# Two-layer encoder: retention, attention, memory attention and product-key experts

A Trainium2 kernel in Tile, and a series of changes to it. Each change is traced through the code, then its result is given.

Each layer runs `mix` (retention and attention heads), then a memory-attention tail for each pair of 128-token blocks, then a product-key expert stage. The tails are generators that `ORDER` interleaves, and the last eight projection steps of `t1` are traced beside `dense.ahead` and the routing steps. For the first `ND` tokens `Dense` evaluates every expert block: `down` multiplies into a `pj` bank, `gelu` writes `ca` and `cb` tiles, `gated` applies the routing gates read back from `Gd`, and `up` accumulates in PSUM banks. The last token block gathers its selected expert rows by indirect DMA. Tile makes the semaphores, and the slots of each tag, taken in code order and freed after the last reader, bound how far the work overlaps.

## The inputs

The reference program's inputs, by name, type and shape:

~~~text
x: float32 [1, 512, 1024]
mem: float32 [1, 256, 1024]
norm_mix: float32 [2, 1024]
w_in: float32 [2, 1024, 3584]
ret_decay_logit: float32 [2, 2, 8]
ret_norm_gain: float32 [2, 512]
att_norm_gain: float32 [2, 512]
w_out: float32 [2, 1024, 1024]
norm_mem: float32 [2, 1024]
norm_mem_kv: float32 [2, 1024]
w_mem_q: float32 [2, 1024, 1024]
w_mem_kv: float32 [2, 1024, 2048]
w_mem_o: float32 [2, 1024, 1024]
norm_ffn: float32 [2, 1024]
peer_w_query: float32 [2, 1024, 2048]
peer_sub_keys: float32 [2, 2, 128, 128]
peer_expert_down: float32 [2, 16384, 1024]
peer_expert_up: float32 [2, 16384, 1024]
norm_final: float32 [1024]
~~~

## The kernel

This version passes the check below.

~~~python
import math
from contextlib import ExitStack
import concourse.bass as bass
import concourse.tile as tile
from concourse import mybir
from concourse._compat import with_exitstack
F32 = mybir.dt.float32
F32R = mybir.dt.float32r
BF = mybir.dt.bfloat16
F16 = mybir.dt.float16
I32 = mybir.dt.int32
U32 = mybir.dt.uint32
U16 = mybir.dt.uint16
AF = mybir.ActivationFunctionType
OP = mybir.AluOpType
AX = mybir.AxisListType.X
PSUM = bass.MemoryType.PSUM
DRAM = bass.MemoryType.DRAM
D = 1024
S = 512
L = 2
NB = 4
KT = 8
MEM = 256
NK = 128
NE = NK * NK
SLOTS = 128
HD = 64
EPS = 1e-6
WREL = 896
SIZES = [16, 8, 5, 4, 3, 2, 2, 2]
NCAND = 50
GSC = 4096.0
ND = 384
TB = 16
OB = 8
GI = 8
QB = 3
CB = 10
LAG = 24
LAG0 = 16
EMIT = (3,) * 8
TCK = {"schedule_with_timeline_sim": True}
RB = 3
CA = 6
ORDER = "0" * 11 + "10" + "1111" + "0" * 8 + "1" * 7
DP = (0, 0, 0, 0, 1, 1, 1, 1)
BANKS = ("s", "s"), ("t", "t"), ("o", "g")
A4 = 3
B2 = 3
WR = 4
KH = 7
AH = 5
NOW = 1
FP = ((0, 0, 0), (0, 1, 1))
GA = 1
GSTEP = 2
SIDE = 262
class Kernel:
    def __init__(self, ctx, tc, a, out):
        self.ctx, self.tc, self.nc, self.a, self.out = ctx, tc, tc.nc, a, out
    def pool(self, st, name, bufs=1, space=None, side=None):
        kw = {"reuse_waits": "tile"} if space is None else {"space": space}
        if side:
            kw["side"] = side
        return st.enter_context(self.tc.tile_pool(name=name, bufs=bufs, **kw))
    def bcast_rows(self, dst, src, offset, n):
        ap = bass.AP(tensor=src.tensor, offset=src.offset + offset, ap=[[0, 128], [1, n]])
        self.nc.sync.dma_start(dst, ap)
    def rstd(self, pool, ss, n, width):
        nc = self.nc
        v = pool.tile([128, width], F32, name="rs_v", bufs=2)
        nc.vector.tensor_scalar(v, ss, 1.0 / n, EPS, op0=OP.mult, op1=OP.add)
        yi = pool.tile([128, width], I32, name="rs_y", bufs=2)
        nc.vector.tensor_scalar(yi, v.bitcast(I32), 1, None, op0=OP.arith_shift_right)
        nc.vector.tensor_scalar(yi, yi, -1.0, 1597463007.0, op0=OP.mult, op1=OP.add)
        y = yi.bitcast(F32)
        b = pool.tile([128, width], F32, name="rs_b", bufs=2)
        for _ in range(3):
            nc.vector.tensor_mul(b, y, y)
            nc.vector.scalar_tensor_tensor(b, b, -0.5, v, op0=OP.mult, op1=OP.mult)
            nc.vector.scalar_tensor_tensor(y, b, 1.5, y, op0=OP.add, op1=OP.mult)
        return y
    def norm_rows(self, pool, xs, gain, keep=None, tag=("nr_h", 2)):
        nc = self.nc
        for i, x in enumerate(xs):
            h = (keep or {}).get(i)
            if h is None:
                h = pool.tile([128, D], F32, name=tag[0], bufs=tag[1])
            ss = pool.tile([128, 1], F32, name="nr_ss", bufs=2)
            nc.scalar.activation(h, x, AF.Square, accum_out=ss)
            r = self.rstd(pool, ss, D, 1)
            nc.vector.scalar_tensor_tensor(h, x, r, gain, op0=OP.mult, op1=OP.mult)
            yield i, h
    def split(self, hi, lo, src):
        self.nc.scalar.activation(hi, src, AF.Copy)
        self.nc.vector.tensor_sub(lo, src, hi)
    def to_T(self, h, out, col, out2=None, col2=0):
        nc = self.nc
        for g in range(2):
            pt = self.ps.tile([128, 4, 128], F32, name="t", bufs=2)
            for k in range(4):
                kk = 4 * g + k
                nc.tensor.transpose(pt[:, k, :], h[:, kk * 128:(kk + 1) * 128], self.ident)
            self.parts(out, (slice(4 * g, 4 * g + 4), slice(col, col + 128)), pt)
            if out2:
                self.parts(out2, (slice(4 * g, 4 * g + 4), slice(col2, col2 + 128)), pt)
    def parts(self, out, at, src):
        o = [t[:, at[0], at[1]] for t in out]
        if len(o) == 2:
            self.split(*o, src)
        else:
            self.nc.scalar.activation(o[0], src, AF.Copy)
    def wload(self, src):
        raw = self.wp.tile([128, D], F32, name="w_raw", bufs=WR)
        self.nc.sync.dma_start(raw if len(src.shape) == 2 else raw.rearrange("p (a b) -> p a b", a=src.shape[1]), src)
        return raw
    def wsplit(self, src, pool=None):
        raw = self.wload(src)
        hi = (pool or self.wp).tile([128, D], F32R, name="w_hi", bufs=2 if pool else 3)
        lo = (pool or self.wp).tile([128, D], F32R, name="w_lo", bufs=2 if pool else 3)
        self.split(hi, lo, raw)
        return hi, lo
    def weights(self, w, c0, full):
        for g in range(2):
            src = w[g * 512:(g + 1) * 512, c0:c0 + 256].rearrange("(k p) c -> p k c", p=128)
            parts = (self.wload(src),) if full else self.wsplit(src)
            yield [t.rearrange("p (k c) -> p k c", k=4) for t in parts]
    def proj_T(self, *args):
        for _ in self.proj_T_steps(*args):
            pass
    def proj_N(self, *args):
        for _ in self.proj_N_steps(*args):
            pass
    def proj_T_steps(self, w, c0, ncols, hT, T, evac):
        nc = self.nc
        pairs = ((0, 0), (0, 1), (1, 0)) if len(hT) == 2 else ((0, 0),)
        for u in range(ncols // 256):
            wt = list(self.weights(w, c0 + u * 256, len(hT) == 1))
            for s in range(2):
                ps = self.ps.tile([128, 512], F32, name="pj", bufs=2)
                for k in range(KT):
                    for x, y in pairs:
                        nc.tensor.matmul(ps[:, :T], wt[k // 4][x][:, k % 4, s * 128:(s + 1) * 128], hT[y][:, k, :T],
                                         start=(k == 0 and x == y), stop=(k == KT - 1 and (x, y) == pairs[-1]))
                evac(u * 2 + s, ps[:, :T])
            yield
    def proj_N_steps(self, w, c0, ncols, hT, blocks, evac):
        nc = self.nc
        pairs = ((0, 0), (0, 1), (1, 0)) if len(hT) == 2 else ((0, 0),)
        for u in range(ncols // 256):
            wt = list(self.weights(w, c0 + u * 256, len(hT) == 1))
            for i in range(blocks):
                ps = self.ps.tile([128, 512], F32, name="pj", bufs=2)
                ts = slice(i * 128, (i + 1) * 128)
                for k in range(KT):
                    for x, y in pairs:
                        nc.tensor.matmul(ps[:, :256], hT[x][:, k, ts], wt[k // 4][y][:, k % 4, :],
                                         start=(k == 0 and x == y), stop=(k == KT - 1 and (x, y) == pairs[-1]))
                evac(i, u * 256, ps[:, :256])
            yield
    def setup(self):
        nc, a = self.nc, self.a
        c = self.consts = self.pool(self.ctx, "consts")
        self.xpool = self.pool(self.ctx, "xres")
        self.wp = self.pool(self.ctx, "wts")
        self.ps = self.pool(self.ctx, "psum", space=PSUM)
        self.ident = c.tile([128, 128], F32, name="ident")
        self.iota_r = c.tile([128, NK, OB], F16, name="iota_r")
        self.iota_c = c.tile([128, NCAND, 16], F16, name="iota_c")
        with ExitStack() as st:
            t = self.pool(st, "setup", side="right")
            jp = t.tile([128, 128], I32, name="jp", bufs=2)
            nc.gpsimd.iota(jp, pattern=[[1, 128]], base=0, channel_multiplier=-1)
            nc.vector.tensor_scalar(self.ident, jp, 0.0, None, op0=OP.is_equal)
            jp = t.tile([128, 128], I32, name="jp", bufs=2)
            nc.gpsimd.iota(jp, pattern=[[1, 128]], base=0, channel_multiplier=0)
            iota = t.tile([128, 128], F32, name="iota")
            nc.vector.tensor_copy(iota, jp)
            nc.vector.tensor_copy(self.iota_r, iota[:, :, None].to_broadcast([128, NK, OB]))
            nc.vector.tensor_copy(self.iota_c, iota[:, :NCAND, None].to_broadcast([128, NCAND, 16]))
        self.x = []
        for b in range(NB):
            t = self.xpool.tile([128, D], F32, name=f"x{b}")
            nc.sync.dma_start(t, a["x"][0, b * 128:(b + 1) * 128, :])
            self.x.append(t)
    def log_gamma(self, pool, l):
        nc = self.nc
        z = pool.tile([128, 16], F32, name="lg_z")
        self.bcast_rows(z, self.a["ret_decay_logit"], l * 16, 16)
        n = pool.tile([128, 16], F32, name="lg_n")
        nc.vector.tensor_scalar(n, z, -1.0, None, op0=OP.mult)
        nc.vector.tensor_tensor(n, z, n, op=OP.min)
        e = pool.tile([128, 16], F32, name="lg_e")
        nc.scalar.activation(e, n, AF.Exp)
        s = pool.tile([128, 16], F32, name="lg_s")
        nc.vector.tensor_scalar(s, e, 2.0, None, op0=OP.add)
        nc.vector.reciprocal(s, s)
        nc.vector.tensor_mul(s, s, e)
        s2 = pool.tile([128, 16], F32, name="lg_s2")
        nc.vector.tensor_mul(s2, s, s)
        p = pool.tile([128, 16], F32, name="lg_p")
        nc.vector.memset(p, 1.0 / 17.0)
        for m in range(15, 0, -2):
            nc.vector.tensor_mul(p, p, s2)
            nc.vector.tensor_scalar(p, p, 1.0 / m, None, op0=OP.add)
        nc.vector.scalar_tensor_tensor(p, p, -2.0, s, op0=OP.mult, op1=OP.mult)
        lg = pool.tile([128, 16], F32, name="lg")
        nc.vector.scalar_tensor_tensor(lg, z, 0.0, p, op0=OP.min, op1=OP.add)
        return lg
    def q_stack(self, sb, p, scale):
        nc = self.nc
        q = sb.tile([128, 2, S], F32R, name="Q", bufs=QB)
        lo = sb.tile([128, S], F32R, name="qlo", bufs=2)
        for j in range(2):
            r = slice(64 * j, 64 * j + 64)
            nc.scalar.activation(q[r, j, :], p[r, :], AF.Copy, scale=scale)
            nc.vector.scalar_tensor_tensor(lo[r, :], p[r, :], scale, q[r, j, :], op0=OP.mult, op1=OP.subtract)
            o = slice(64 - 64 * j, 128 - 64 * j)
            nc.scalar.dma_start(q[o, j, :].bitcast(F32), lo[r, :].bitcast(F32))
        return q
    def k_stack(self, sb, p, scale):
        nc = self.nc
        hi = sb.tile([128, 2, S], F32R, name="K1", bufs=QB)
        lo = sb.tile([128, 2, S], F32R, name="K2", bufs=QB)
        for j in range(2):
            r = slice(64 * j, 64 * j + 64)
            o = slice(64 - 64 * j, 128 - 64 * j)
            nc.scalar.activation(hi[r, j, :], p[r, :], AF.Copy, scale=scale)
            nc.scalar.dma_start(hi[o, j, :].bitcast(F32), hi[r, j, :].bitcast(F32))
            nc.vector.scalar_tensor_tensor(lo[r, j, :], p[r, :], scale, hi[r, j, :], op0=OP.mult, op1=OP.subtract)
            nc.scalar.dma_start(lo[o, j, :].bitcast(F32), lo[r, j, :].bitcast(F32))
        return hi, lo
    def heads(self, sb, w, cq, ck, hT, sq, sk):
        for u in range(2):
            qs, ks = [], []
            self.proj_T(w, cq + u * 256, 256, hT, S, lambda ct, p: qs.append(self.q_stack(sb, p, sq)))
            self.proj_T(w, ck + u * 256, 256, hT, S, lambda ct, p: ks.append(self.k_stack(sb, p, sk)))
            for c in range(2):
                for j in range(2):
                    yield 4 * u + 2 * c + j, qs[c][:, j, :], [k[:, j, :] for k in ks[c]]
    def norm_heads(self, sb, cat, gain, g, silu=None):
        nc = self.nc
        c = slice(256 * g, 256 * g + 256)
        v = cat[:, :, c]
        sq = sb.tile([128, NB, 256], F32, name="nr_h", bufs=2)
        nc.scalar.activation(sq, v, AF.Square)
        ss = sb.tile([128, 16], F32, name="hss", bufs=2)
        nc.vector.reduce_sum(ss, sq.rearrange("p b (h d) -> p (b h) d", d=HD), axis=AX)
        r = self.rstd(sb, ss, HD, 16)
        nc.vector.tensor_mul(sq.rearrange("p b (h d) -> p b h d", d=HD), v.rearrange("p b (h d) -> p b h d", d=HD),
                             r.rearrange("p (b h) -> p b h", b=NB)[:, :, :, None].to_broadcast([128, NB, 4, HD]))
        if silu is not None:
            nc.vector.tensor_mul(sq, sq, silu[:, :, c])
        nc.vector.tensor_mul(v, sq, gain[:, None, c].to_broadcast([128, NB, 256]))
    def mix(self, l, kvp):
        nc, a, ps = self.nc, self.a, self.ps
        with ExitStack() as st:
            early = ExitStack()
            ea = self.pool(early, "early")
            sb = self.pool(st, "late", side="right")
            lg = self.log_gamma(sb, l)
            relp = ea.tile([128, WREL], F16, name="relp")
            nc.sync.dma_start(relp, a["relpos"])
            reln = ea.tile([128, WREL], F16, name="reln")
            nc.sync.dma_start(reln, a["relneg"])
            gain = sb.tile([128, D], F32, name="gain")
            self.bcast_rows(gain, a["norm_mix"], l * D, D)
            hT = (sb.tile([128, KT, S], F32R, name="T_hi"), sb.tile([128, KT, S], F32R, name="T_lo"))
            for b, h in self.norm_rows(sb, self.x, gain):
                self.to_T(h, hT, b * 128)
            w = a["w_in"][l]
            def N_out(c0, silu=False):
                t = ea.tile([128, NB, 512], F32, name="rv", bufs=2)
                def evac(i, c, p):
                    o = t[:, i, c:c + 256]
                    if silu:
                        nc.scalar.activation(o, p, AF.Exp, scale=-1.0)
                        nc.vector.tensor_scalar(o, o, 1.0, None, op0=OP.add)
                        nc.vector.reciprocal(o, o)
                        nc.vector.tensor_mul(o, p, o)
                    else:
                        nc.scalar.activation(o, p, AF.Copy)
                self.proj_N(w, c0, 512, hT, NB, evac)
                return t
            rv = N_out(1024)
            cat = sb.tile([128, NB, D], F32, name="cat")
            for h, q, ks in self.heads(ea, w, 0, 512, hT, 1.0, HD ** -0.5):
                dm = ea.tile([128, WREL], F32, name="dm", bufs=2)
                nc.vector.tensor_scalar(dm, relp, lg[:, h:h + 1], None, op0=OP.mult)
                nc.vector.scalar_tensor_tensor(dm, reln, lg[:, 8 + h:9 + h], dm, op0=OP.mult, op1=OP.add)
                nc.scalar.activation(dm, dm, AF.Exp)
                pts = []
                for kb in range(NB):
                    s = ps.tile([128, 512], F32, name="s", bufs=2)
                    for i in range(2):
                        nc.tensor.matmul(s, ks[i][:, kb * 128:(kb + 1) * 128], q, start=(i == 0), stop=(i == 1))
                    pt = ea.tile([128, 512], F32, name="pt", bufs=5)
                    o = 384 - 128 * kb
                    nc.vector.tensor_mul(pt, s, dm[:, o:o + 512])
                    pts.append(pt)
                po = ps.tile([128, NB, HD], F32, name="og"[h % 2])
                for qb in range(NB):
                    for kb in range(NB):
                        nc.tensor.matmul(po[:, qb, :], pts[kb][:, qb * 128:(qb + 1) * 128],
                                         rv[:, kb, h * HD:(h + 1) * HD], start=(kb == 0), stop=(kb == NB - 1))
                nc.scalar.activation(cat[:, :, h * HD:(h + 1) * HD], po, AF.Copy)
            gcat = sb.tile([128, D], F32, name="gain")
            self.bcast_rows(gcat[:, :512], a["ret_norm_gain"], l * 512, 512)
            self.bcast_rows(gcat[:, 512:], a["att_norm_gain"], l * 512, 512)
            silu = N_out(1536, True)
            for g in range(2):
                self.norm_heads(sb, cat, gcat, g, silu)
            av = N_out(3072)
            den = sb.tile([128, 8, NB], F32, name="den")
            rden = sb.tile([128, 8, NB], F32, name="rden")
            for h, q, ks in self.heads(ea, w, 2048, 2560, hT, HD ** -0.5, 1.0):
                if h == KH:
                    kT = self.mem_norm(l, sb)
                bias = ea.tile([128, WREL], F32, name="dm", bufs=2)
                nc.sync.dma_start(bias, a["att_bias"][h])
                po = ps.tile([128, NB, HD], F32, name="og"[h % 2])
                for qb in range(NB):
                    s = ps.tile([128, 512], F32, name="s", bufs=2)
                    for i in range(2):
                        nc.tensor.matmul(s, q[:, qb * 128:(qb + 1) * 128], ks[i], start=(i == 0), stop=(i == 1))
                    p = ea.tile([128, 512], F32, name="p", bufs=3)
                    m = ea.tile([128, 2], F32, name="m", bufs=4)
                    o = 384 - 128 * qb
                    nc.vector.tensor_tensor_reduce(p, s, bias[:, o:o + 512], 1.0, -3e38, OP.add, OP.max, m[:, 0:1])
                    nc.vector.tensor_scalar(m[:, 1:2], m[:, 0:1], -1.0, None, op0=OP.mult)
                    nc.scalar.activation(p, p, AF.Exp, bias=m[:, 1:2], accum_out=den[:, h, qb:qb + 1])
                    tp = ps.tile([128, 4, 128], F32, name="t", bufs=2)
                    for kb in range(NB):
                        nc.tensor.transpose(tp[:, kb, :], p[:, kb * 128:(kb + 1) * 128], self.ident)
                    pt = ea.tile([128, 4, 128], F32, name="pt", bufs=5)
                    if qb % 2:
                        nc.scalar.activation(pt, tp, AF.Copy)
                    else:
                        nc.vector.tensor_copy(pt, tp)
                    for kb in range(NB):
                        nc.tensor.matmul(po[:, qb, :], pt[:, kb, :], av[:, kb, h * HD:(h + 1) * HD],
                                         start=(kb == 0), stop=(kb == NB - 1))
                nc.vector.reciprocal(rden[:, h, :], den[:, h, :])
                nc.vector.tensor_mul(cat[:, :, 512 + h * HD:512 + (h + 1) * HD], po,
                                     rden[:, h, :, None].to_broadcast([128, NB, HD]))
                if h % 4 == 3:
                    self.norm_heads(sb, cat, gcat, 2 + h // 4)
            early.close()
            kv = self.mem_kv(l, self.pool(kvp, "kv"), kT)
            next(kv)
            cst = ExitStack()
            cp = self.pool(cst, "ct")
            cT = (cp.tile([128, KT, S], F32R, name="C_hi"), cp.tile([128, KT, S], F32R, name="C_lo"))
            for k in range(KT):
                pt = ps.tile([128, NB, 128], F32, name="t", bufs=2)
                for b in range(NB):
                    nc.tensor.transpose(pt[:, b, :], cat[:, b, k * 128:(k + 1) * 128], self.ident)
                self.split(cT[0][:, k, :], cT[1][:, k, :], pt.rearrange("p b t -> p (b t)"))
            def ev_x(i, c, p):
                nc.vector.tensor_add(self.x[i][:, c:c + 256], p, self.x[i][:, c:c + 256])
            self.proj_N(a["w_out"][l], 0, D, cT, NB, ev_x)
            for _ in kv:
                pass
            cst.close()
    def mem_norm(self, l, sb):
        nc, a = self.nc, self.a
        kT = sb.tile([128, KT, S], F32R, name="T_hi")
        kT = (kT[:, :, :MEM], kT[:, :, MEM:])
        t = sb.tile([128, 4, D], F32, name="T_lo")
        self.bcast_rows(t[:, 3, :], a["norm_mem_kv"], l * D, D)
        for i in range(2):
            x = t[:, i, :]
            nc.sync.dma_start(x, a["mem"][0, i * 128:(i + 1) * 128, :])
            ss = sb.tile([128, 1], F32, name="nr_ss", bufs=2)
            nc.scalar.activation(t[:, 2, :], x, AF.Square, accum_out=ss)
            r = self.rstd(sb, ss, D, 1)
            nc.vector.scalar_tensor_tensor(x, x, r, t[:, 3, :], op0=OP.mult, op1=OP.mult)
            self.to_T(x, kT, i * 128)
        return kT
    def mem_kv(self, l, lp, hT):
        nc, a = self.nc, self.a
        self.mk = lp.tile([128, KT, MEM], F32, name="mk")
        self.mv = lp.tile([128, 2, D], F32, name="mv")
        def ev_k(ct, p):
            nc.scalar.activation(self.mk[:, ct, :], p, AF.Copy, scale=256 ** -0.5)
        self.proj_T(a["w_mem_kv"][l], 0, D, hT, MEM, ev_k)
        yield
        def ev_v(i, c, p):
            nc.scalar.activation(self.mv[:, i, c:c + 256], p, AF.Copy)
        self.proj_N(a["w_mem_kv"][l], D, D, hT, 2, ev_v)
    def tail(self, l, pair, pools, gp, lp):
        nc, a, ps = self.nc, self.a, self.ps
        sb = pools["tail"]
        xs = self.x[2 * pair:2 * pair + 2]
        gain = sb.tile([128, D], F32, name="a4", bufs=A4)
        self.bcast_rows(gain, a["norm_mem"], l * D, D)
        def operand(full, name):
            if full:
                return sb.tile([128, KT, 256], F32, name=name),
            return sb.tile([128, KT, 256], F32R, name="P_hi"), sb.tile([128, KT, 256], F32R, name="P_lo")
        hT = operand(FP[pair][0], "P_lo")
        for b, h in self.norm_rows(sb, xs, gain, tag=("a4", A4)):
            self.to_T(h, hT, b * 128)
        yield
        qT = gp.tile([128, KT, 256], F32, name="mq", bufs=2)
        def ev_q(ct, p):
            nc.scalar.activation(qT[:, ct, :], p, AF.Copy)
        yield from self.proj_T_steps(a["w_mem_q"][l], 0, D, hT, 256, ev_q)
        oT = operand(FP[pair][1], "P_hi")
        for hh in range(2):
            pT = sb.tile([128, 2, 2, 256], F32, name="a4", bufs=A4)
            for b in range(2):
                s = ps.tile([128, 2, 256], F32, name="s", bufs=2)
                for j in range(2):
                    for k in range(2):
                        c = 2 * (2 * hh + j) + k
                        nc.tensor.matmul(s[:, j, :], qT[:, c, b * 128:(b + 1) * 128], self.mk[:, c, :],
                                         start=(k == 0), stop=(k == 1))
                m = sb.tile([128, 8], F32, name="mm", bufs=4)
                nc.vector.reduce_max(m[:, 0:2], s, axis=AX)
                nc.vector.tensor_scalar(m[:, 2:4], m[:, 0:2], -1.0, None, op0=OP.mult)
                p = sb.tile([128, 2, 256], F32, name="b2", bufs=B2)
                for j in range(2):
                    nc.scalar.activation(p[:, j, :], s[:, j, :], AF.Exp, bias=m[:, 2 + j:3 + j],
                                         accum_out=m[:, 4 + j:5 + j])
                nc.vector.reciprocal(m[:, 6:8], m[:, 4:6])
                for j in range(2):
                    nc.scalar.activation(p[:, j, :], p[:, j, :], AF.Copy, scale=m[:, 6 + j:7 + j])
                tp = ps.tile([128, 4, 128], F32, name="t", bufs=2)
                for j in range(2):
                    for mb in range(2):
                        nc.tensor.transpose(tp[:, 2 * j + mb, :], p[:, j, mb * 128:(mb + 1) * 128], self.ident)
                nc.scalar.activation(pT.rearrange("p j m t -> p (j m) t")[:, :, b * 128:(b + 1) * 128], tp, AF.Copy)
            for j in range(2):
                hd = 2 * hh + j
                po = ps.tile([128, 2, 256], F32, name="o", bufs=1)
                for dc in range(2):
                    c = 2 * hd + dc
                    for mb in range(2):
                        nc.tensor.matmul(po[:, dc, :], self.mv[:, mb, c * 128:(c + 1) * 128], pT[:, j, mb, :],
                                         start=(mb == 0), stop=(mb == 1))
                self.parts(oT, (slice(2 * hd, 2 * hd + 2), slice(0, 256)), po)
            yield
        def ev_x(i, c, p):
            nc.vector.tensor_add(xs[i][:, c:c + 256], p, xs[i][:, c:c + 256])
        yield from self.proj_N_steps(a["w_mem_o"][l], 0, D, oT, 2, ev_x)
        gain = sb.tile([128, D], F32, name="a4", bufs=A4)
        self.bcast_rows(gain, a["norm_ffn"], l * D, D)
        d = 2 * pair * 128
        inner = d + 256 <= ND
        if inner:
            hT = [t[:, :, d:d + 256] for t in self.hT]
        else:
            hT = pools["hq"].tile([128, KT, 256], F32, name="hq"),
        keep = {}
        for i in range(2):
            b = 2 * pair + i
            if b * 128 >= ND:
                keep[i] = self.hn[b] = lp.tile([128, D], F32, name=f"hn{b}")
        for i, h in self.norm_rows(sb, xs, gain, keep, ("a4", A4)):
            b = 2 * pair + i
            self.to_T(h, hT, i * 128, self.hT if b * 128 < ND and not inner else None, b * 128)
        yield
        sb = pools["tail"]
        R = [Route(self, l, 2 * pair + i, gp, lp) for i in range(2)]
        self.routes += R
        q2 = {}
        def ev_p(ct, p):
            hd, c = divmod(ct, 2)
            if c == 0:
                q2[0] = sb.tile([128, 2, 256], F32, name="b2", bufs=B2)
            nc.scalar.activation(q2[0][:, c, :], p, AF.Copy)
            if c == 0:
                return
            for i in range(2):
                sc = ps.tile([128, 2, 128], F32, name="s", bufs=2)
                for cc in range(2):
                    nc.tensor.matmul(sc[:, cc, :], q2[0][:, cc, i * 128:(i + 1) * 128], self.keysT[:, cc, :],
                                     start=True, stop=True)
                wk = sb.tile([128, 2, 128], F32, name="b2", bufs=B2)
                for cc in range(2):
                    self.top16(R[i].sv[:, hd, cc, :], R[i].si[:, hd, cc, :], sc[:, cc, :], wk[:, cc, :])
        yield from self.proj_T_steps(a["peer_w_query"][l], 0, 2048, hT, 256, ev_p)
    def top16(self, v, idx, src, wk):
        nc = self.nc
        nc.vector.max(v[:, 0:8], src)
        nc.vector.max_index(idx[:, 0:8], v[:, 0:8], src)
        nc.vector.match_replace(wk, v[:, 0:8], src, -3e38)
        nc.vector.max(v[:, 8:16], wk)
        nc.vector.max_index(idx[:, 8:16], v[:, 8:16], wk)
    def sparse(self, b, r, gp, lp):
        nc, a = self.nc, self.a
        ei = r.ei
        act = lp.tile([128, SLOTS], F32, name=f"act{b}")
        c = lp.tile([128, SLOTS], F32, name=f"cf{b}")
        def gather(tab, j):
            t = gp.tile([128, D], F32, name="row", bufs=RB)
            nc.gpsimd.indirect_dma_start(out=t, out_offset=None, in_=tab,
                                         in_offset=bass.IndirectOffsetOnAxis(ap=ei[:, j:j + 1], axis=0))
            return t
        for j in range(SLOTS):
            t = gather(a["expert_down"], j)
            nc.vector.scalar_tensor_tensor(t, t, 1.0, self.hn[b], op0=OP.mult, op1=OP.mult, accum_out=act[:, j:j + 1])
            yield
        nc.scalar.activation(c, act, AF.Gelu_apprx_tanh)
        nc.vector.tensor_mul(c, c, r.g)
        for j in range(SLOTS):
            t = gather(a["expert_up"], j)
            nc.vector.scalar_tensor_tensor(self.x[b], t, c[:, j:j + 1], self.x[b], op0=OP.mult, op1=OP.add)
            yield
    def layer(self, l):
        nc, a = self.nc, self.a
        with ExitStack() as lst:
            st = lst.enter_context(ExitStack())
            self.mix(l, st)
            lp = self.pool(lst, "layer", side="right")
            dp = self.pool(lst, "gdram", space=DRAM)
            self.hn, self.routes = {}, []
            self.Gd = dp.tile([ND // TB, 128, NK, TB], F32, name="Gd")
            self.hT = (lp.tile([128, KT, ND], F32R, name="hT_hi"), lp.tile([128, KT, ND], F32R, name="hT_lo"))
            self.keysT = lp.tile([128, 2, NK], F32, name="keysT")
            nc.sync.dma_start(self.keysT, a["keys_T"][l].rearrange("c d k -> d c k"))
            gst = lst.enter_context(ExitStack())
            gp = self.pool(gst, "gates", side="right")
            pst = lst.enter_context(ExitStack())
            hq = self.pool(pst, "hq", side="right")
            pools = {"tail": self.pool(st, "tail"), "hq": hq}
            t0, t1 = (self.tail(l, pair, pools, gp, lp) for pair in range(2))
            for t in ORDER:
                take((t0, t1)[int(t)], 1)
            st.close()
            dense = Dense(self, l, self.pool(lst, "dense"))
            pools["tail"] = self.pool(pst, "peer")
            side = chain(*[r.choose() for r in self.routes])
            for n in range(8):
                take(t1, 1)
                dense.ahead(DP[n])
                take(side, EMIT[n])
            take(t1, 1000)
            pst.close()
            dense.more = self.pool(lst, "more")
            take(side, 13 * NOW - sum(EMIT))
            dense.first(chain(side, *[r.choose() for r in self.routes[2:] if r.b * 128 < ND]))
            gst.close()
            late = self.pool(lst, "late")
            def sparse():
                for r in self.routes:
                    if r.b * 128 >= ND:
                        r.sb = late
                        yield from r.half(0)
                        yield from r.half(1)
                        r.rows(lp)
                        yield from self.sparse(r.b, r, late, lp)
            dense.rest(late, sparse())
    def final(self):
        nc, a = self.nc, self.a
        with ExitStack() as st:
            sb = self.pool(st, "fin")
            gain = sb.tile([128, D], F32, name="gain")
            self.bcast_rows(gain, a["norm_final"], 0, D)
            for b, h in self.norm_rows(sb, self.x, gain):
                nc.sync.dma_start(self.out[0, b * 128:(b + 1) * 128, :], h)
class Dense:
    def __init__(self, k, l, sb):
        self.k, self.l, self.sb = k, l, sb
        self.nb = ND // 128
        self.gview = k.Gd.rearrange("n p i t -> p n i t")
        self.acc, self.started = {}, set()
        self.ca, self.cb = {}, {}
        self.n = 0
    def bank(self, b):
        for h in range(2):
            self.acc[b, h] = self.k.ps.tile([128, 512], F32, name=BANKS[b][h], bufs=BANKS[b].count(BANKS[b][h]))
    def load_gates(self, pool, i1, b0, b1, name, bufs):
        n = 128 // TB
        gt = pool.tile([128, (b1 - b0) * n, GI, TB], F32, name=name, bufs=bufs)
        self.k.nc.sync.dma_start(gt, self.gview[:, b0 * n:b1 * n, i1:i1 + GI, :])
        return gt
    def down(self, i1):
        k = self.k
        dh, dl = (t.rearrange("p (k e) -> p k e", k=KT) for t in k.wsplit(k.a["down_T"][self.l, i1]))
        hi, lo = k.hT
        pa = k.ps.tile([128, 512], F32, name="pj", bufs=2)
        for kk in range(KT):
            for x, y in ((dh, hi), (dh, lo), (dl, hi)):
                k.nc.tensor.matmul(pa[:, :ND], x[:, kk, :], y[:, kk, :], start=(kk == 0 and x is dh and y is hi),
                                   stop=(kk == KT - 1 and x is dl))
        return pa
    def gelu(self, pool, pa, b0, b1, name, bufs):
        c = pool.tile([128, (b1 - b0) * 128], F32, name=name, bufs=bufs)
        self.k.nc.scalar.activation(c, pa[:, b0 * 128:b1 * 128], AF.Gelu_apprx_tanh)
        return c
    def gated(self, c, gt, i1):
        v = c.rearrange("p (n t) -> p n t", t=TB)
        self.k.nc.vector.tensor_mul(v, v, gt[:, :, i1 % GI, :])
        n = c.shape[1]
        ch = self.sb.tile([128, ND], F32R, name="ch", bufs=2)
        cl = self.sb.tile([128, ND], F32R, name="cl", bufs=2)
        self.k.split(ch[:, :n], cl[:, :n], c)
        return ch, cl
    def up(self, c, gt, i1, b0, b1, last=False):
        k = self.k
        r = self.l * NE + i1 * NK
        uu = k.wsplit(k.a["expert_up"][r:r + NK, :], pool=self.sb)
        cc = self.gated(c, gt, i1)
        for b in range(b0, b1):
            s = slice((b - b0) * 128, (b - b0 + 1) * 128)
            for x, y in ((0, 0), (0, 1), (1, 0)):
                for h in range(2):
                    k.nc.tensor.matmul(self.acc[b, h], cc[x][:, s], uu[y][:, h * 512:(h + 1) * 512],
                                       start=(b, h) not in self.started, stop=last and x == 1)
                    self.started.add((b, h))
    def ahead(self, n):
        for i1 in range(self.n, min(self.n + n, LAG)):
            pa = self.down(i1)
            self.ca[i1] = self.gelu(self.sb, pa, 0, NOW, "ca", CA)
            m = i1 >= LAG0
            self.cb[i1] = self.gelu(self.more if m else self.sb, pa, NOW, self.nb, "cb", LAG - LAG0 if m else LAG0)
            self.n = i1 + 1
    def first(self, gates):
        for b in range(2):
            self.bank(b)
        for i1 in range(LAG):
            if i1 % GI == 0:
                ga = self.load_gates(self.sb, i1, 0, NOW, "gta", GA)
            self.ahead(i1 + 1 + CA - 2 - self.n)
            self.up(self.ca.pop(i1), ga, i1, 0, NOW)
            take(gates, GSTEP)
        take(gates, 1000)
    def rest(self, sb, side):
        k = self.k
        self.bank(2)
        owed = 0.0
        for i1 in range(LAG, NK):
            if i1 % GI == 0:
                gt = self.load_gates(sb, i1, 0, self.nb, "gt", 2)
            self.up(self.gelu(sb, self.down(i1), 0, self.nb, "c", 3), gt, i1, 0, self.nb, i1 == NK - 1)
            n = i1 - LAG - 4
            if 0 <= n < LAG:
                if n % GI == 0:
                    gb = self.load_gates(sb, n, NOW, self.nb, "gtb", 1)
                self.up(self.cb.pop(n), gb, n, NOW, self.nb)
            owed += SIDE / (NK - LAG)
            take(side, int(owed))
            owed -= int(owed)
        take(side, 1000)
        for (b, h), t in self.acc.items():
            x = k.x[b][:, h * 512:(h + 1) * 512]
            k.nc.vector.tensor_add(x, t, x)
class Route:
    def __init__(self, k, l, b, sb, lp):
        self.k, self.l, self.b, self.sb = k, l, b, sb
        i = b % 2
        if b * 128 >= ND:
            i, sb = b, lp
        self.sv = sb.tile([128, 8, 2, 16], F32, name=f"sv{i}")
        self.si = sb.tile([128, 8, 2, 16], U32, name=f"si{i}")
        self.ef = sb.tile([128, SLOTS], F32, name=f"ef{i}")
        self.g = lp.tile([128, SLOTS], F32, name=f"g{b}")
    def half(self, hf):
        nc, sb = self.k.nc, self.sb
        hs = slice(4 * hf, 4 * hf + 4)
        sv, si = self.sv[:, hs], self.si[:, hs]
        sif = sb.tile([128, 4, 2, 16], F32, name="sif")
        nc.vector.tensor_copy(sif, si)
        cand = sb.tile([128, 4, NCAND], F32, name="cand")
        cande = sb.tile([128, 4, NCAND], F32, name="cande")
        o = 0
        for r, n in enumerate(SIZES):
            nc.vector.tensor_add(cand[:, :, o:o + n], sv[:, :, 0, r:r + 1].to_broadcast([128, 4, n]), sv[:, :, 1, 0:n])
            nc.vector.scalar_tensor_tensor(cande[:, :, o:o + n], sif[:, :, 0, r:r + 1].to_broadcast([128, 4, n]),
                                           float(NK), sif[:, :, 1, 0:n], op0=OP.mult, op1=OP.add)
            o += n
        nc.vector.tensor_add(cand[:, :, o:o + 8], sv[:, :, 0, 8:16], sv[:, :, 1, 0:1].to_broadcast([128, 4, 8]))
        nc.vector.scalar_tensor_tensor(cande[:, :, o:o + 8], sif[:, :, 0, 8:16], float(NK),
                                       sif[:, :, 1, 0:1].to_broadcast([128, 4, 8]), op0=OP.mult, op1=OP.add)
        best = sb.tile([128, 4, 16], F32, name="best")
        pos = sb.tile([128, 4, 16], U32, name="pos")
        for h in range(4):
            wk = sb.tile([128, NCAND], F32, name="wkc")
            self.k.top16(best[:, h, :], pos[:, h, :], cand[:, h, :], wk)
        posf = sb.tile([128, 4, 16], F16, name="posf")
        nc.vector.tensor_copy(posf, pos)
        for h in range(0, 4, 2):
            wide = sb.tile([128, 2, NCAND, 16], U16, name="wide")
            nc.scalar.activation(wide, cande[:, h:h + 2, :, None].to_broadcast([128, 2, NCAND, 16]), AF.Copy)
            pick = sb.tile([128, 2, NCAND, 16], U16, name="pick")
            nc.vector.tensor_tensor(pick, self.k.iota_c[:, None].to_broadcast([128, 2, NCAND, 16]),
                                    posf[:, h:h + 2, None, :].to_broadcast([128, 2, NCAND, 16]), op=OP.is_equal)
            nc.vector.tensor_mul(pick, pick, wide)
            n = NCAND
            while n > 2:
                m = n // 2
                nc.vector.tensor_add(pick[:, :, 0:m], pick[:, :, 0:m], pick[:, :, n - m:n])
                n -= m
            yield
            o = (4 * hf + h) * 16
            nc.vector.tensor_add(self.ef[:, o:o + 32].rearrange("p (h j) -> p h j", j=16), pick[:, :, 0], pick[:, :, 1])
        gd = sb.tile([128, 4, 16], F32, name="gd")
        nc.vector.tensor_sub(gd, best, best[:, :, 0:1].to_broadcast([128, 4, 16]))
        nc.scalar.activation(gd, gd, AF.Exp)
        gs = sb.tile([128, 4], F32, name="gs", bufs=2)
        nc.vector.reduce_sum(gs, gd, axis=AX)
        nc.vector.reciprocal(gs, gs)
        nc.vector.tensor_mul(self.g[:, hf * 64:hf * 64 + 64].rearrange("p (h k) -> p h k", k=16), gd,
                             gs[:, :, None].to_broadcast([128, 4, 16]))
    def choose(self):
        yield from self.half(0)
        yield from self.half(1)
        yield from self.gates()
    def rows(self, lp):
        self.ei = lp.tile([128, SLOTS], I32, name=f"ei{self.b}")
        self.k.nc.vector.tensor_scalar(self.ei, self.ef, float(self.l * NE), None, op0=OP.add)
    def gates(self):
        k, nc, sb, ps = self.k, self.k.nc, self.sb, self.k.ps
        tp = ps.tile([128, 4, 128], F32, name="o", bufs=1)
        nc.tensor.transpose(tp[:, 0, :], self.ef, k.ident)
        nc.tensor.transpose(tp[:, 1, :], self.g, k.ident)
        ei = sb.tile([128, SLOTS], I32, name="gi_e")
        nc.vector.tensor_copy(ei, tp[:, 0, :])
        ii = sb.tile([128, 3, SLOTS], I32, name="gi_i")
        nc.vector.tensor_scalar(ii[:, 0, :], ei, 127, None, op0=OP.bitwise_and)
        nc.vector.tensor_scalar(ii[:, 1, :], ei, 7, 15, op0=OP.arith_shift_right, op1=OP.bitwise_and)
        nc.vector.tensor_scalar(ii[:, 2, :], ei, 11, None, op0=OP.arith_shift_right)
        iT = sb.tile([128, 3, 128], F16, name="gi_T")
        nc.vector.tensor_copy(iT, ii)
        gg = sb.tile([128, 2, 128], F16, name="gi_g")
        nc.scalar.activation(gg[:, 0, :], tp[:, 1, :], AF.Copy, scale=GSC)
        nc.vector.scalar_tensor_tensor(gg[:, 1, :], tp[:, 1, :], GSC, gg[:, 0, :], op0=OP.mult, op1=OP.subtract)
        def same(j, n, name):
            t = sb.tile([128, n, 128], F16, name=name)
            v = [128, n, 128 // OB, OB]
            nc.vector.tensor_tensor(t.rearrange("p n (a b) -> p n a b", b=OB),
                                    k.iota_r[:, 0:n, None, :].to_broadcast(v),
                                    iT[:, j, None, :].rearrange("p n (a b) -> p n a b", b=OB).to_broadcast(v),
                                    op=OP.is_equal)
            return t
        low, high = same(1, 16, "gi_v"), [None, same(2, 8, "gi_u")]
        high[0] = sb.tile([128, 8, 128], F16, name="gi_w")
        for j in range(2):
            nc.vector.tensor_mul(high[j], high[1], gg[:, j, None, :].to_broadcast([128, 8, 128]))
        yield
        for tb in range(128 // TB):
            stage = sb.tile([128, NK, TB], F32, name="mq", bufs=2)
            for ob in range(TB // OB):
                ts = slice(tb * TB + ob * OB, tb * TB + ob * OB + OB)
                oh = [sb.tile([128, NK, OB], F16, name=f"oh{j}", bufs=2) for j in range(3)]
                nc.vector.tensor_tensor(oh[2], k.iota_r, iT[:, 0, None, ts].to_broadcast([128, NK, OB]),
                                        op=OP.is_equal)
                v = [128, 8, 16, OB]
                for j in range(2):
                    nc.vector.tensor_mul(oh[j].rearrange("p (u v) t -> p u v t", u=8),
                                         high[j][:, :, None, ts].to_broadcast(v), low[:, None, :, ts].to_broadcast(v))
                for q in range(OB // 4):
                    pg = ps.tile([128, 4, 128], F32, name="go"[q % 2], bufs=1)
                    for j in range(4):
                        t = q * 4 + j
                        nc.tensor.matmul(pg[:, j, :], oh[2][:, :, t], oh[0][:, :, t], start=True, stop=False)
                        nc.tensor.matmul(pg[:, j, :], oh[2][:, :, t], oh[1][:, :, t], start=False, stop=True)
                    o = ob * OB + q * 4
                    nc.scalar.activation(stage[:, :, o:o + 4], pg.rearrange("p t i -> p i t"), AF.Copy,
                                         scale=1.0 / GSC)
            nc.sync.dma_start(k.Gd[self.b * 128 // TB + tb], stage)
            yield
def take(it, n):
    for _ in range(n):
        if next(it, it) is it:
            return
def chain(*its):
    for it in its:
        yield from it
@with_exitstack
def peer_encoder(ctx, tc, a, out):
    k = Kernel(ctx, tc, a, out)
    k.setup()
    for l in range(L):
        k.layer(l)
    k.final()
def _constants(np):
    p = np.arange(128)[:, None]
    rel = np.arange(WREL)[None, :] - 384 - p
    d = np.abs(rel)
    count = (d <= 64).astype(np.float64)
    count += (d % 4 == 0) & (d <= 256)
    count += (d % 16 == 0)
    logc = np.where(count > 0, np.log(np.maximum(count, 1.0)), -1e30)
    slopes = 2.0 ** -(np.arange(8) + 1.0)
    bias = np.where(count[None] > 0, logc[None] - slopes[:, None, None] * d[None], -1e30)
    return {"relpos": np.maximum(rel, 0).astype(np.float16), "relneg": np.maximum(-rel, 0).astype(np.float16),
            "att_bias": bias.astype(np.float32)}
def _arrays(np, inputs):
    t = {k: np.ascontiguousarray(v) for k, v in inputs.items()}
    down, up, keys = t.pop("peer_expert_down"), t.pop("peer_expert_up"), t.pop("peer_sub_keys")
    t["keys_T"] = np.ascontiguousarray(keys.transpose(0, 1, 3, 2))
    t["expert_down"] = down.reshape(L * NE, D)
    t["expert_up"] = up.reshape(L * NE, D)
    t["down_T"] = np.ascontiguousarray(down.reshape(L, NK, NK, KT, 128).transpose(0, 1, 4, 3, 2))
    t.update(_constants(np))
    return t
def kernel(**inputs):
    import numpy as np
    import concourse.bacc as bacc
    from concourse.bass_utils import run_bass_kernel_spmd
    arrays = _arrays(np, inputs)
    nc = bacc.Bacc("TRN2", target_bir_lowering=False, num_devices=1)
    aps = {k: nc.dram_tensor(f"in_{k}", v.shape, mybir.dt.from_np(v.dtype), kind="ExternalInput").ap()
           for k, v in arrays.items()}
    out = nc.dram_tensor("out_0", (1, S, D), F32, kind="ExternalOutput").ap()
    with tile.TileContext(nc, **TCK) as tc:
        peer_encoder(tc, aps, out)
    r = run_bass_kernel_spmd(nc, [{f"in_{k}": v for k, v in arrays.items()}], core_ids=[0])
    return r.results[0]["out_0"]
~~~

## The check

Each version is built for the chip and then run in the instruction-level simulator with its race detector on. The run must end, and the outputs must be finite and agree with the reference within bounds. A version can fail by a data race (a PSUM bank conflict among them), a semaphore race, a deadlock, NaN or inf, wrong values, a read of memory that it has not written, or a refusal by the build. The simulator fills memory that was never written with NaN and refuses most reads of bytes that still belong to an earlier tile. Tile gives a tile its slot at its first write; tiles of one tag take their slots in the order in which the code first writes them, while other ready work may be reordered; a deadlock over slots is found when the kernel is built.

## Change 1, to the kernel above

~~~diff
--- before.py
+++ after.py
@@ -37,14 +37,13 @@
 GI = 8
 QB = 3
 CB = 10
-LAG = 24
-LAG0 = 16
-EMIT = (3,) * 8
+LAG = 16
+EMIT = (2,)
 TCK = {"schedule_with_timeline_sim": True}
 RB = 3
 CA = 6
 ORDER = "0" * 11 + "10" + "1111" + "0" * 8 + "1" * 7
-DP = (0, 0, 0, 0, 1, 1, 1, 1)
+DP = (2,) * 8
 BANKS = ("s", "s"), ("t", "t"), ("o", "g")
 A4 = 3
 B2 = 3
@@ -522,26 +521,24 @@
             self.keysT = lp.tile([128, 2, NK], F32, name="keysT")
             nc.sync.dma_start(self.keysT, a["keys_T"][l].rearrange("c d k -> d c k"))
             gst = lst.enter_context(ExitStack())
+            hq = self.pool(gst, "hq", side="right")
             gp = self.pool(gst, "gates", side="right")
-            pst = lst.enter_context(ExitStack())
-            hq = self.pool(pst, "hq", side="right")
             pools = {"tail": self.pool(st, "tail"), "hq": hq}
             t0, t1 = (self.tail(l, pair, pools, gp, lp) for pair in range(2))
             for t in ORDER:
                 take((t0, t1)[int(t)], 1)
             st.close()
+            pools["tail"] = self.pool(lst, "peer")
             dense = Dense(self, l, self.pool(lst, "dense"))
-            pools["tail"] = self.pool(pst, "peer")
-            side = chain(*[r.choose() for r in self.routes])
+            side = chain(*[r.choose() for r in self.routes[:NOW]])
             for n in range(8):
                 take(t1, 1)
                 dense.ahead(DP[n])
-                take(side, EMIT[n])
+                take(side, EMIT[n] if n < len(EMIT) else EMIT[-1])
             take(t1, 1000)
-            pst.close()
-            dense.more = self.pool(lst, "more")
-            take(side, 13 * NOW - sum(EMIT))
-            dense.first(chain(side, *[r.choose() for r in self.routes[2:] if r.b * 128 < ND]))
+            take(side, 1000)
+            gates = chain(*[r.choose() for r in self.routes[NOW:] if r.b * 128 < ND])
+            dense.first(gates)
             gst.close()
             late = self.pool(lst, "late")
             def sparse():
@@ -615,8 +612,7 @@
         for i1 in range(self.n, min(self.n + n, LAG)):
             pa = self.down(i1)
             self.ca[i1] = self.gelu(self.sb, pa, 0, NOW, "ca", CA)
-            m = i1 >= LAG0
-            self.cb[i1] = self.gelu(self.more if m else self.sb, pa, NOW, self.nb, "cb", LAG - LAG0 if m else LAG0)
+            self.cb[i1] = self.gelu(self.sb, pa, NOW, self.nb, "cb", LAG)
             self.n = i1 + 1
     def first(self, gates):
         for b in range(2):
~~~

The change lowers `LAG` to 16, keeps all `cb` tiles in the dense pool, moves `hq` and `peer` to longer-lived stacks, finishes the first route before `dense.first`, and has `dense.ahead` trace two blocks per step. Two things are to be checked: whether `hq`, `gates`, `peer` and `dense` fit in SBUF together, and whether each `ca` write finds a slot whose release does not depend on that write.

With tiles padded to 32 bytes, the bytes per partition are 61,504 for `consts`, `xres` and `wts`, 35,840 for `layer`, 55,008 for `gates`, 8,192 for `hq`, 6,144 for `peer` and 46,080 for `dense`. The sum is 212,768. The Trainium skill's page "SBUF — State Buffer" leaves 224 − 16, about 208 KiB, so the pools fit.

`ca` 0 to 15 are all traced before the first `up`, with `CA = 6`. A `ca` is released by the split in `gated`, which needs `ch` (`bufs=2`). `gated` for 0 and 1 fills both, so `ca` 0 to 7 get slots and `ca` 8 waits for `ca` 2, which waits for a third `ch`.

`ch` is freed by `up(0)`, which needs a `w_raw`. Meanwhile `down(8)` and `down(9)` hold both `pj` slots, since `gelu` cannot read them out. The `t1` steps at `n` = 5 and 6 therefore keep two `w_raw` tiles each, all four, and `down(12)` waits ahead of `up(0)` for one. Each write waits on the next, back to `ca` 8.

Verdict: it deadlocks.

Result: the version deadlocked.

~~~text
DeadlockException: Deadlock detected!
Tile ch_7765 (needed by I-7767, InstActivation from kernel.py::95) is waiting for a slot of tag 'ch' (without tag= or offset=, a tile's tag is its name) of pool 'dense' (bufs=2); all of that tag's slots are held by ch_7581, ch_7669.
Tile ca_6890 (needed by I-6891, InstActivation from kernel.py::589) is waiting for a slot of tag 'ca' (without tag= or offset=, a tile's tag is its name) of pool 'dense' (bufs=6); all of that tag's slots are held by ca_6251, ca_6286, ca_6453, ca_6488, ca_6659, ca_6694.
Tile w_raw_7321 (needed by I-7322, InstDMACopy from kernel.py::115) is waiting for a slot of tag 'w_raw' (without tag= or offset=, a tile's tag is its name) of pool 'wts' (bufs=4); all of that tag's slots are held by w_raw_7037, w_raw_7039, w_raw_7268, w_raw_7270.
[cut]
~~~

## Change 2, to the kernel above

~~~diff
--- before.py
+++ after.py
@@ -37,9 +37,8 @@
 GI = 8
 QB = 3
 CB = 10
-LAG = 24
-LAG0 = 16
-EMIT = (3,) * 8
+LAG = 16
+EMIT = (2,)
 TCK = {"schedule_with_timeline_sim": True}
 RB = 3
 CA = 6
@@ -52,7 +51,7 @@
 KH = 7
 AH = 5
 NOW = 1
-FP = ((0, 0, 0), (0, 1, 1))
+FP = ((0, 1, 0), (1, 1, 1))
 GA = 1
 GSTEP = 2
 SIDE = 262
@@ -522,26 +521,24 @@
             self.keysT = lp.tile([128, 2, NK], F32, name="keysT")
             nc.sync.dma_start(self.keysT, a["keys_T"][l].rearrange("c d k -> d c k"))
             gst = lst.enter_context(ExitStack())
+            hq = self.pool(gst, "hq", side="right")
             gp = self.pool(gst, "gates", side="right")
-            pst = lst.enter_context(ExitStack())
-            hq = self.pool(pst, "hq", side="right")
             pools = {"tail": self.pool(st, "tail"), "hq": hq}
             t0, t1 = (self.tail(l, pair, pools, gp, lp) for pair in range(2))
             for t in ORDER:
                 take((t0, t1)[int(t)], 1)
             st.close()
+            pools["tail"] = self.pool(lst, "peer")
             dense = Dense(self, l, self.pool(lst, "dense"))
-            pools["tail"] = self.pool(pst, "peer")
-            side = chain(*[r.choose() for r in self.routes])
+            side = chain(*[r.choose() for r in self.routes[:NOW]])
             for n in range(8):
                 take(t1, 1)
                 dense.ahead(DP[n])
-                take(side, EMIT[n])
+                take(side, EMIT[n] if n < len(EMIT) else EMIT[-1])
             take(t1, 1000)
-            pst.close()
-            dense.more = self.pool(lst, "more")
-            take(side, 13 * NOW - sum(EMIT))
-            dense.first(chain(side, *[r.choose() for r in self.routes[2:] if r.b * 128 < ND]))
+            take(side, 1000)
+            gates = chain(*[r.choose() for r in self.routes[NOW:] if r.b * 128 < ND])
+            dense.first(gates)
             gst.close()
             late = self.pool(lst, "late")
             def sparse():
@@ -615,8 +612,7 @@
         for i1 in range(self.n, min(self.n + n, LAG)):
             pa = self.down(i1)
             self.ca[i1] = self.gelu(self.sb, pa, 0, NOW, "ca", CA)
-            m = i1 >= LAG0
-            self.cb[i1] = self.gelu(self.more if m else self.sb, pa, NOW, self.nb, "cb", LAG - LAG0 if m else LAG0)
+            self.cb[i1] = self.gelu(self.sb, pa, NOW, self.nb, "cb", LAG)
             self.n = i1 + 1
     def first(self, gates):
         for b in range(2):
~~~

The change lowers `LAG` to 16 with one `cb` pool, reorders the `hq`, `gates` and `peer` pools, finishes the first route before `dense.first`, and uses full F32 operands in more tail projections through `FP`. Two things are to be checked: whether `weights` and `operand` give each projection matching types and free `P_hi` and `P_lo` slots, and whether the pools open together fit in SBUF.

`FP[0]` gives a split query operand and a full output operand; `FP[1]` makes both full. `weights` receives `len(hT) == 1` as `full`, so an F32 operand meets raw F32 weights with one product, and an F32R pair meets split F32R weights with three. In code order `P_hi` is written by `hT` of `t0`, `oT` of `t0` and `oT` of `t1`; `P_lo` by `hT` of `t0` and `hT` of `t1`. The eleven leading zeros of `ORDER` trace the last reads of `t0` before `t1` writes, and `oT` follows the query projection that reads `hT`. Types and slots hold.

Open together are `consts`, `xres` and `wts` (61,504 bytes per partition), `layer` (35,840), `gates` (55,008), `hq` (8,192), `peer` (6,144) and `dense` (46,080): 212,768, below the limit of about 212,800. Earlier, `kv` and `tail` (51,584) stand in place of `peer` and `dense`; later, `late` (59,360) stands in place of `hq` and `gates`; both sums are smaller.

Four `ca` are written beside `t1`. In `dense.first`, `ca` `i1 + 4` precedes `up(i1)` and reuses the slot of `i1 - 2`, whose `gated` is already traced. Sixteen `cb` have sixteen slots.

Verdict: it passes the check.

Result: the version passed the check.

## Change 3, on top of change 2

~~~diff
--- before.py
+++ after.py
@@ -43,7 +43,7 @@
 RB = 3
 CA = 6
 ORDER = "0" * 11 + "10" + "1111" + "0" * 8 + "1" * 7
-DP = (0, 0, 0, 0, 1, 1, 1, 1)
+DP = (2,) * 8
 BANKS = ("s", "s"), ("t", "t"), ("o", "g")
 A4 = 3
 B2 = 3
~~~

The change sets every entry of `DP` to 2, so all sixteen `LAG` blocks of `down` and `gelu` are traced among the last eight steps of `t1`. Two things are to be checked: whether the `pj` tiles used by `down` are released so that the later projections of `t1` can proceed, and whether the `ca` tiles alive before the first `up` fit in `CA` slots.

`pj` has `bufs=2`. A `pj` tile from `down` is freed once both `gelu` calls have read it, and the first of these writes a `ca` tile. At `n` = 4 `down(8)` and `down(9)` take both `pj` slots, and the projection of `t1` at `n` = 5 comes next in the tag's order. Its start therefore depends on `ca` 8 getting a slot.

Sixteen `ca` are traced before the first `up`, against `CA = 6`. The split in `gated` is the last read of a `ca` and needs `ch` (`bufs=2`), so `gated` for 0 and 1 frees two slots and the one for 2 waits. That makes room for `ca` 0 to 7 only; `ca` 8 waits for `ca` 2.

`ca` 2 needs a `ch` freed by the matmuls of `up(0)`, which need an `expert_up` load in `w_raw`. The `t1` steps at `n` = 5 and 6, stalled for `pj`, hold two raw weight tiles each, all of `WR = 4`, and `down(12)` stands before `up(0)` for the next. The `pj` they want is held for `ca` 8, so nothing moves.

Verdict: it deadlocks.

Result: the version deadlocked.

~~~text
DeadlockException: Deadlock detected!
Tile ch_7435 (needed by I-7437, InstActivation from kernel.py::95) is waiting for a slot of tag 'ch' (without tag= or offset=, a tile's tag is its name) of pool 'dense' (bufs=2); all of that tag's slots are held by ch_7251, ch_7339.
Tile ca_6560 (needed by I-6561, InstActivation from kernel.py::589) is waiting for a slot of tag 'ca' (without tag= or offset=, a tile's tag is its name) of pool 'dense' (bufs=6); all of that tag's slots are held by ca_5921, ca_5956, ca_6123, ca_6158, ca_6329, ca_6364.
Tile w_raw_6991 (needed by I-6992, InstDMACopy from kernel.py::115) is waiting for a slot of tag 'w_raw' (without tag= or offset=, a tile's tag is its name) of pool 'wts' (bufs=4); all of that tag's slots are held by w_raw_6707, w_raw_6709, w_raw_6938, w_raw_6940.
[cut]
~~~

## Change 4, on top of change 2

~~~diff
--- before.py
+++ after.py
@@ -41,9 +41,9 @@
 EMIT = (2,)
 TCK = {"schedule_with_timeline_sim": True}
 RB = 3
-CA = 6
+CA = 3
 ORDER = "0" * 11 + "10" + "1111" + "0" * 8 + "1" * 7
-DP = (0, 0, 0, 0, 1, 1, 1, 1)
+DP = (1,) * 8
 BANKS = ("s", "s"), ("t", "t"), ("o", "g")
 A4 = 3
 B2 = 3
@@ -51,7 +51,7 @@
 KH = 7
 AH = 5
 NOW = 1
-FP = ((0, 1, 0), (1, 1, 1))
+FP = ((0, 0, 0), (0, 1, 1))
 GA = 1
 GSTEP = 2
 SIDE = 262
~~~

The change halves `CA` to 3, has `dense.ahead` trace one block in each of the eight steps, and returns `FP` to split operands for three tail projections. Two things are to be checked: whether the `ca` tiles written before `dense.first` reaches its first `up` fit in `CA` slots, and whether the split operands get their `P_hi` and `P_lo` slots in order across both pairs.

One block per step writes `ca` 0 to 7 before the first `up`, with `CA = 3`. `gated` reads a `ca` last when it splits into `ch` (`bufs=2`). For 0 and 1 it can do so, which frees two slots, so `ca` 0 to 4 are written and `ca` 5 needs the slot of `ca` 2. `gated` for 2 needs a `ch` that only the matmuls of `up(0)` free.

`gelu` cannot read out the `pj` of `down(5)`, and `down(6)` takes the second `pj` slot, its `ca` queued behind. The `t1` projection at `n` = 7 finds neither free. Its evacuation leads to the last `sc` tiles, tag `s`; `bank(0)` gives `acc` the same tag, first written afterwards by `up(0)`. So `up(0)` waits for that projection, the projection for `pj`, `pj` for `ca` 5, and `ca` 5 for `up(0)`.

The operands are in order: `P_hi` and `P_lo` pass from `hT` to `oT` of `t0` and then to `hT` of `t1`, each write traced after the previous tile's last projection; `oT` of `t1` then takes `P_hi`.

Verdict: it deadlocks.

Result: the version deadlocked.

~~~text
DeadlockException: Deadlock detected!
Tile gta_8215 (needed by I-8216, InstDMACopy from kernel.py::575) is waiting for a slot of tag 'gta' (without tag= or offset=, a tile's tag is its name) of pool 'dense' (bufs=1); all of that tag's slots are held by gta_7292.
Tile ch_7485 (needed by I-7487, InstActivation from kernel.py::95) is waiting for a slot of tag 'ch' (without tag= or offset=, a tile's tag is its name) of pool 'dense' (bufs=2); all of that tag's slots are held by ch_7301, ch_7389.
Tile ca_6946 (needed by I-6947, InstActivation from kernel.py::589) is waiting for a slot of tag 'ca' (without tag= or offset=, a tile's tag is its name) of pool 'dense' (bufs=3); all of that tag's slots are held by ca_6383, ca_6554, ca_6750.
[cut]
~~~

## Change 5, on top of change 2

~~~diff
--- before.py
+++ after.py
@@ -41,9 +41,9 @@
 EMIT = (2,)
 TCK = {"schedule_with_timeline_sim": True}
 RB = 3
-CA = 6
+CA = 3
 ORDER = "0" * 11 + "10" + "1111" + "0" * 8 + "1" * 7
-DP = (0, 0, 0, 0, 1, 1, 1, 1)
+DP = (1,) * 8
 BANKS = ("s", "s"), ("t", "t"), ("o", "g")
 A4 = 3
 B2 = 3
~~~

The change halves `CA` to 3 and has `dense.ahead` trace one block in each of the eight steps beside `t1`, instead of four blocks in the last four. Two things are to be checked: whether `dense.first` finds every `ca` entry that it pops given its new `ahead` count, and whether each `ca` slot is released by an `up` that can run before the next `ca` write needs it.

The loop beside `t1` leaves `self.n` at 8. In `dense.first` the count `i1 + 1 + CA - 2 - self.n` is `i1 + 2 - self.n`, which is zero or less up to `i1` = 6 and 1 from `i1` = 7, until `LAG` stops it at 16. Entry `i1` always exists when `self.ca.pop(i1)` runs, so the first place holds.

Eight `ca` writes precede the first `up`, against three slots. `gated` frees a `ca` by splitting it into `ch` (`bufs=2`); for 0 and 1 that works, so `ca` 0 to 4 are written. `ca` 5 waits for `ca` 2, whose split waits for a `ch` held until `up(0)` multiplies.

`down(5)` keeps its `pj` because `gelu` waits, and `down(6)` keeps the other of two. The last `t1` projection, at `n` = 7, gets no `pj`, so its `sc` tiles of tag `s` are not written. The `acc` tiles of `up(0)` use tag `s` and come after them in code order. `up(0)` thus waits on `pj`, which waits on `ca` 5, which waits on `up(0)`: the build deadlocks.

Verdict: it deadlocks.

Result: the version deadlocked.

~~~text
DeadlockException: Deadlock detected!
Tile gta_7885 (needed by I-7886, InstDMACopy from kernel.py::575) is waiting for a slot of tag 'gta' (without tag= or offset=, a tile's tag is its name) of pool 'dense' (bufs=1); all of that tag's slots are held by gta_6962.
Tile ch_7155 (needed by I-7157, InstActivation from kernel.py::95) is waiting for a slot of tag 'ch' (without tag= or offset=, a tile's tag is its name) of pool 'dense' (bufs=2); all of that tag's slots are held by ch_6971, ch_7059.
Tile ca_6616 (needed by I-6617, InstActivation from kernel.py::589) is waiting for a slot of tag 'ca' (without tag= or offset=, a tile's tag is its name) of pool 'dense' (bufs=3); all of that tag's slots are held by ca_6053, ca_6224, ca_6420.
[cut]
~~~
